# A change to a kernel

A Trainium2 kernel in raw Bass. Each change is traced through the code before it is run; then its result is given, and at the end why.

## The inputs

From the reference program:

~~~python
D_MODEL = 2048
BATCH = 1
SEQ = 256
DEPTH = 1
DEC_BATCH = 8
DEC_SEQ = 4
PAST_LEN = 2048
PAGE_SIZE = 128
MIX_WIDTH = D_MODEL
MLSTM_WIDTH = MIX_WIDTH // 2
MLSTM_HEADS = 4
MLSTM_HEAD_DIM = MLSTM_WIDTH // MLSTM_HEADS
MLSTM_CHUNK = 64
SSM_WIDTH = MIX_WIDTH - MLSTM_WIDTH
SSM_GROUP = 16
SSM_GROUPS = SSM_WIDTH // SSM_GROUP
SSM_STATE = 64
PLE_DIM = 256
PEER_HEADS = 8
PEER_KEYS = 128
PEER_EXPERTS = PEER_KEYS * PEER_KEYS
PEER_TOPK = 16
PEER_KEY_DIM = 128
PEER_BLOCK = 128
EPS = 1e-6
OFF_Q = 0
OFF_K = OFF_Q + MLSTM_WIDTH
OFF_V = OFF_K + MLSTM_WIDTH
OFF_O = OFF_V + MLSTM_WIDTH
OFF_I = OFF_O + MLSTM_WIDTH
OFF_F = OFF_I + MLSTM_HEADS
OFF_U = OFF_F + MLSTM_HEADS
IN_COLS = OFF_U + SSM_WIDTH
kernel_name = 'hymba_mlstm_s5_peer_decode_step'
~~~

The reference program's inputs, by name, type and shape:

~~~text
x_prompt: float32 [1, 256, 2048]
x_sample: float32 [8, 4, 2048]
state_mlstm_C: float32 [1, 8, 4, 256, 256]
state_mlstm_n: float32 [1, 8, 4, 256]
state_mlstm_m: float32 [1, 8, 4]
state_ssm_re: float32 [1, 8, 64, 64]
state_ssm_im: float32 [1, 8, 64, 64]
p_prompt: float32 [1, 1, 256, 256]
p_sample: float32 [1, 8, 4, 256]
norm_mix: float32 [1, 2048]
w_in: float32 [1, 2048, 5128]
b_igate: float32 [1, 4]
b_fgate: float32 [1, 4]
mlstm_norm: float32 [1, 1024]
ssm_A_re: float32 [1, 64, 64]
ssm_A_im: float32 [1, 64, 64]
ssm_B_re: float32 [1, 64, 64, 16]
ssm_B_im: float32 [1, 64, 64, 16]
ssm_C_re: float32 [1, 64, 16, 64]
ssm_C_im: float32 [1, 64, 16, 64]
ssm_D: float32 [1, 64, 16]
ssm_log_dt: float32 [1, 64]
w_glu: float32 [1, 1024, 1024]
b_glu: float32 [1, 1024]
w_out: float32 [1, 2048, 2048]
norm_ffn: float32 [1, 2048]
peer_w_q: float32 [1, 2048, 1024]
peer_keys: float32 [1, 8, 2, 128, 64]
peer_u: float32 [1, 16384, 2048]
peer_v: float32 [1, 16384, 2048]
norm_ple: float32 [1, 2048]
w_ple_gate: float32 [1, 2048, 2048]
w_ple_proj: float32 [1, 256, 2048]
norm_final: float32 [2048]
~~~

## The kernel

This version passes the check below. Parts that the changes do not touch are left out, as marked.

~~~python
from contextlib import ExitStack
import itertools
import math
import concourse.bass as bass
from concourse import mybir
F32 = mybir.dt.float32
F32R = mybir.dt.float32r
U32 = mybir.dt.uint32
ALU = mybir.AluOpType
ACT = mybir.ActivationFunctionType
AX = mybir.AxisListType
P = 128
D = 2048
KD = D // P
TP, NB, NS = 256, 8, 4
# ... lines 16 to 31 left out
O_Z = 2 * NJ * T
# ... lines 33 to 48 left out
    def do(self, ins, sem=None):
        s = self.chain if sem is None else sem
        ins.then_inc(s, 1)
        self.n[s.name] = self.n.get(s.name, 0) + 1
        self.open[s.name] = s
    def settle(self):
        for name, s in self.open.items():
            n = self.n[name]
            if self.per is not None:
                i, per = self.per
                self.eng.wait_ge(s, i * per.get(name, 0) + n)
            else:
                self.eng.wait_ge(s, n)
        self.open = {}
# ... lines 63 to 70 left out
def build(nc, ins, outs):
    ctx = ExitStack()
    with ctx:
        def sb(name, shape, dt=F32):
# ... lines 75 to 80 left out
        def sem(name):
            if name not in sems:
                sems[name] = ctx.enter_context(nc.semaphore(name))
            return sems[name]
# ... lines 85 to 104 left out
        banks = ctx.enter_context(nc.psum_tensor("ps", [P, 4096], F32))
        ps = [banks[:, 512 * i:512 * (i + 1)] for i in range(8)]
# ... lines 107 to 117 left out
        natural = [ring[:, 0, 2048 * s:2048 * s + 2048] for s in range(2)]
        part_h = alias("part_h", ring_at + 16384, 4, 512)
        part_l = alias("part_l", ring_at + 16384 + 8192, 4, 512)
        act_h = alias("act_h", sb_at["gel"], 2, TP)
        act_l = alias("act_l", sb_at["ex3"], 2, TP)
        identr = alias("identr", sb_at["m0"], P)
        def wk(off, *shape):
            n = math.prod(shape)
            ap = work[:, off:off + n]
            if len(shape) == 2:
                ap = ap.rearrange("p (a b) -> p a b", b=shape[1])
            elif len(shape) == 3:
                ap = ap.rearrange("p (a b c) -> p a b c", b=shape[1], c=shape[2])
            return ap
# ... lines 132 to 137 left out
        xin = wk(O_Z, 3, D)
# ... lines 139 to 167 left out
        def dve_squares(v, n, added):
            acc, sq, before = nT[:, 0, :], nT[:, 1, :], n // 2
            def one(i, c, s):
                h = low[:, ds(i * (2 * T) + c * T, T)]
                v.wait_ge(sem(added), i * 2 + (c + 1))
                if isinstance(i, int) and (i, c) == (0, 0):
                    v.tensor_tensor(acc, h, h, ALU.mult).then_inc(sem("acc_done"), 1)
# ... lines 175 to 178 left out
                v.tensor_tensor(acc, acc, sq, ALU.add).then_inc(sem("acc_done"), 1)
# ... lines 180 to 212 left out
        def dve_norm(v, o, n, high=None, lo=None):
            v.wait_ge(sem("ss_done"), n + 1)
            o.do(v.tensor_scalar(rs[:], ps[7][:, 0:T], 1.0 / D, EPS, ALU.mult, ALU.add), sem("ms_ready"))
# ... lines 216 to 231 left out
        def act_norm_high(act, o, n, high, beside=None):
            for k in range(KD):
# ... lines 234 to 236 left out
                o.do(act.copy(high[:, k, :], gel[:, k % 2, :]), sem("n_high"))
# ... lines 238 to 271 left out
        def tile_pair(sp, name, src, i):
            base = TRIPLE[name][0]
            for s in range(2):
# ... lines 275 to 278 left out
                sp.dma_start(natural[s].rearrange("p (k n) -> p k n", n=P), src(i, s)).then_inc(sem(f"nat_in{s}"), 16)
# ... lines 280 to 311 left out
        def high_parts(act, o, name, evac, per, only_first=False, ahead=False):
            base, _ = TRIPLE[name]
            def quarter(i, c, s, head):
                act.wait_ge(sem(f"nat_in{s}"), i * 16 + 16 * ((base + c) // 2 + 1))
                for q in range(4):
# ... lines 317 to 319 left out
                    o.do(act.copy(part_h[:, q, :], natural[s][:, 512 * k:512 * k + 512]), sem("high_done"))
# ... lines 321 to 325 left out
        def low_parts(v, o, name, bank, evac, per, only_first=False, ahead=False):
            base, _ = TRIPLE[name]
            def quarter(i, c, s, head):
                for q in range(4):
                    v.wait_ge(sem("high_done"), i * 8 + (4 * (base + c) + q + 1))
                    k = part_of(name, q)
                    src = natural[s][:, 512 * k:512 * k + 512] if bank is None else bank(q)
# ... lines 333 to 341 left out
        def dve_s5_setup(v, o):
# ... lines 343 to 381 left out
            o.do(v.tensor_tensor(t, fre, fim, ALU.add))
# ... lines 383 to 386 left out
            o.do(v.tensor_scalar(k, are, 1.0, None, ALU.subtract))
# ... lines 388 to 393 left out
            o.do(v.tensor_tensor(fre, fre, c, ALU.add))
            o.do(v.tensor_tensor(fim, fim, k, ALU.subtract))
# ... lines 396 to 400 left out
            o.do(v.tensor_scalar(rows8, ps[5][0:8, 0:T], gb8[:, 0:1], None, ALU.add), sem("gate_copied"))
# ... lines 402 to 410 left out
            for q, op in ((0, ALU.subtract), (1, ALU.add)):
# ... lines 412 to 417 left out
        def cmul_add(v, o, dst, a, src, tmp):
            o.do(v.tensor_tensor(tmp[0], a[0], src[0], ALU.mult))
            o.do(v.tensor_tensor(tmp[1], a[1], src[1], ALU.mult))
            o.do(v.tensor_tensor(tmp[2], a[0], src[1], ALU.mult))
            o.do(v.tensor_tensor(tmp[3], a[1], src[0], ALU.mult))
            o.settle()
            o.do(v.tensor_tensor(dst[0], dst[0], tmp[0], ALU.add))
            o.do(v.tensor_tensor(dst[1], dst[1], tmp[2], ALU.add))
            o.settle()
            o.do(v.tensor_tensor(dst[0], dst[0], tmp[1], ALU.subtract))
            o.do(v.tensor_tensor(dst[1], dst[1], tmp[3], ALU.add))
            o.settle()
        def cmul(v, o, dst, a, src, tmp):
            o.do(v.tensor_tensor(tmp[0], a[0], src[0], ALU.mult))
            o.do(v.tensor_tensor(tmp[1], a[1], src[1], ALU.mult))
            o.do(v.tensor_tensor(tmp[2], a[0], src[1], ALU.mult))
            o.do(v.tensor_tensor(tmp[3], a[1], src[0], ALU.mult))
            o.settle()
            o.do(v.tensor_tensor(dst[0], tmp[0], tmp[1], ALU.subtract))
            o.do(v.tensor_tensor(dst[1], tmp[2], tmp[3], ALU.add))
            o.settle()
        CMUL = 8
        def dve_s5_scan(v, o):
# ... lines 441 to 449 left out
            smp = [s[:, :, TP:T].rearrange("p j (b s) -> p s j b", s=NS) for s in st]
            s0 = [s0T[:, q, :].rearrange("p (b j) -> p j b", j=NJ) for q in range(2)]
            aB = [bc(x, NB) for x in a]
            for s in range(NS):
                src = s0 if s == 0 else [x[:, s - 1] for x in smp]
                cmul_add(v, o, [x[:, s] for x in smp], aB, src, [t[:, :, 0:NB] for t in tS])
            chk = [s[:, :, 0:TP].rearrange("p j (k t) -> p t j k", t=CH) for s in st]
# ... lines 457 to 462 left out
            end = [s[:, :, CH - 1:TP:CH] for s in st]
# ... lines 464 to 479 left out
            for q in range(2):
                o.do(v.tensor_copy(send[:, q, 0, :], st[q][:, :, TP - 1]))
                o.do(v.tensor_copy(send[:, q, 1:1 + NB, :],
                                   st[q][:, :, TP + NS - 1:T:NS].rearrange("p j b -> p b j")))
# ... lines 484 to 510 left out
        def smp4(x):
            return x[:, :, TP:T].rearrange("p h (b s) -> p h b s", s=NS)
# ... lines 513 to 516 left out
        def sp_mlstm(sp):
            sp.wait_ge(sem("sout_ready"), 1)
            for q, (a, b) in enumerate(((5, 10), (6, 11))):
# ... lines 520 to 558 left out
        def pe_mlstm(pe):
# ... lines 560 to 563 left out
            for g in range(12):
                arr, rest = divmod(g, 6)
                i, half = divmod(rest, 2)
# ... lines 567 to 569 left out
                for j in range(4):
                    m = pe.transpose(ps[g % 4][0:n, j * P:(j + 1) * P],
                                     zT[:, 8 + 8 * arr + 4 * half + j, t0:t0 + n], ident[:])
# ... lines 573 to 575 left out
            for q, row in enumerate((rI, r7)):
                for i, (t0, n) in enumerate(TOK):
# ... lines 578 to 584 left out
            def products_with_q(h):
# ... lines 586 to 594 left out
                for c in range(2):
                    m = pe.matmul(ps[0][0:TS, 384:384 + TS], ks[c][:, TP:T], qs[c][:, TP:T], start=(c == 0), stop=(c == 1))
# ... lines 597 to 607 left out
            for h in range(H):
# ... lines 609 to 613 left out
                def both(bank, lhs, before):
# ... lines 615 to 618 left out
                    return pe.matmul(bank[:, TP:T], lhs(2), S[0:TS, 384:416], start=False, stop=True)
                def den_before(bank):
                    for c in range(2):
                        pe.matmul(bank[:, TP:T], ones[:], qn[:, 2 + c, hs, :], start=(c == 0), stop=False)
                both(ps[1], lambda i: ones[0:TOK[i][1], :], den_before).then_inc(sem("den_done"), 1)
                for e in range(2):
                    c0 = h * DH + e * P
                    def num_before(bank):
                        pe.wait_ge(sem("qc_copied"), h + 1)
                        pe.matmul(bank[:, TP:T], nbs[0:TS, e * P:(e + 1) * P], ident[0:TS, 0:TS], start=True, stop=False)
# ... lines 629 to 662 left out
        def act_mlstm(act, o):
            act.wait_ge(sem("n0_done"), 1)
            o.do(act.copy(n0T.rearrange("p a b c -> p (a b c)"), ps[4][:, 0:64]), sem("n0_copied"))
            for g in range(12):
                arr, rest = divmod(g, 6)
                i, half = divmod(rest, 2)
# ... lines 669 to 671 left out
                o.do(act.copy(dst[0:n, i, 512 * half:512 * half + 512], ps[g % 4][0:n, 0:512]), sem("tok_copied"))
            act.wait_ge(sem("m_ready"), 1)
            o.settle()
            o.do(act.activation(r2, r6, ACT.Exp, scale=-1.0))
            o.do(act.activation(w0, w0, ACT.Exp))
            o.do(act.activation(r7, r7, ACT.Exp), sem("wk_ready"))
            def weights_of(h):
                S = S_[h % 2]
                act.wait_ge(sem("sarg_ready"), h + 1)
                o.do(act.activation(S[:, 0:384], S[:, 0:384], ACT.Exp, scale=-1.0))
                o.do(act.activation(S[0:TS, 384:416], S[0:TS, 384:416], ACT.Exp, scale=-1.0), sem("sexp_ready"))
                act.wait_ge(sem("qc_done"), h + 1)
                o.do(act.copy(nbs[0:TS, :], ps[4][0:TS, 0:DH]), sem("qc_copied"))
            weights_of(0)
            for h in range(H):
                act.wait_ge(sem("pc_done"), h + 1)
                o.do(act.copy(pC[:, 2 * h:2 * h + 2, :], ps[4][:, 0:512].rearrange("p (a b) -> p a b", a=2)),
# ... lines 689 to 700 left out
            o.do(act.copy(nrow[0:72, :], ps[5][0:72, 0:P]), sem("nrow_copied"))
        def split_mix(v, o, c0, n, name):
# ... lines 703 to 706 left out
            for c in range(c0, c0 + n):
                o.do(v.tensor_tensor(mix_l[:, c, :], mix[:, c, :], mix_h[:, c, :].bitcast(F32), ALU.subtract), sem(name))
        def dve_gate_rows(v, o):
# ... lines 710 to 714 left out
            o.do(v.scalar_tensor_tensor(flat(rF), flat(rF), 0.0, flat(r2), ALU.min, ALU.subtract))
            o.settle()
            o.do(v.memset(r7[:, :, 0:1], 0.0))
            o.do(v.memset(r7[:, :, TP:T:NS], 0.0))
            o.settle()
            o.do(v.tensor_tensor_scan(flat(r3), flat(r7), flat(rF), 0.0, ALU.mult, ALU.add))
            o.settle()
            o.do(v.tensor_tensor(flat(rI), flat(rI), flat(r3), ALU.subtract))
            o.do(v.tensor_scalar(flat(r7), flat(r7), 1.0, -NEG, ALU.subtract, ALU.mult))
# ... lines 724 to 727 left out
            first = r4[:, :, TP:T:NS]
            o.do(v.tensor_tensor(first, first, m0b.rearrange("p b h -> p h b"), ALU.max))
            o.settle()
            o.do(v.tensor_tensor_scan(flat(r5), flat(r7), flat(r4), 0.0, ALU.add, ALU.max))
            o.settle()
            o.do(v.tensor_tensor(flat(r6), flat(r3), flat(r5), ALU.add))
            w4 = w0.rearrange("p h (b s) -> p h b s", s=NS)
            o.do(v.tensor_tensor(w4, bc(m0b.rearrange("p b h -> p h b"), NS), smp4(r5), ALU.subtract))
            o.do(v.tensor_tensor(r7[:, :, 0:TP], rI[:, :, 0:TP], r5[:, :, TP - 1:TP].to_broadcast([P, H, TP]),
                                 ALU.subtract))
            o.do(v.tensor_tensor(smp4(r7), smp4(rI), smp4(r5)[:, :, :, NS - 1:NS].to_broadcast([P, H, NB, NS]),
                                 ALU.subtract))
            o.settle()
            o.do(v.tensor_copy(mrow[0:1, 0:4], r6[0:1, :, TP - 1]), sem("m_ready"))
            v.wait_ge(sem("bc_done"), 8)
            o.do(v.tensor_copy(mrow[0:1, 4:36].rearrange("p (b h) -> p b h", h=H),
                               r6[0:1, :, TP + NS - 1:T:NS].rearrange("p h b -> p b h")), sem("mrow_ready"))
        def dve_mlstm(v, o):
# ... lines 746 to 761 left out
            def weights_of(h):
# ... lines 763 to 765 left out
                for i, (lo, hi, t0) in enumerate(((0, 256, 0), (256, 384, 128), (384, 416, TP))):
                    n = TOK[i][1]
                    o.do(v.tensor_scalar(S[0:n, lo:hi], r5[0:n, h, t0:t0 + hi - lo], cols[0:n, 4 * i + h:4 * i + h + 1],
                                         0.0, ALU.subtract, ALU.max), sem("sarg_ready") if i == 2 else None)
                qs = zT[:, 2 * h:2 * h + 2, TP:T]
# ... lines 771 to 797 left out
            for h in range(H):
# ... lines 799 to 808 left out
                for b in range(NB):
                    v.wait_ge(sem("cn_done"), NB * h + b + 1)
                    cs = CR[h % 2][:, b].rearrange("p a b -> p (a b)")
                    o.do(v.scalar_tensor_tensor(cs, cs, w0[:, h, NS * b + NS - 1:NS * b + NS],
                                                ps[6 + b % 2][:, 0:512], ALU.mult, ALU.add), sem("cn_read"))
# ... lines 814 to 816 left out
                o.do(v.tensor_tensor(ncol[:, 1:9, h, :], ntmp, ps[5][:, 2:18].rearrange("p (c b) -> p b c", c=2),
                                     ALU.add), sem("nc_read"))
# ... lines 819 to 823 left out
                o.do(v.tensor_scalar(rs[:], ps[1][:, 0:T], 1.0 / DH, EPS, ALU.mult, ALU.add), sem("hms_ready"))
# ... lines 825 to 845 left out
        iF = wk(9832, 2, 2 * TK)
        eq = wk(9896, 2, 2 * TK, TK)
# ... lines 848 to 854 stand in the diff
        e12 = wk(X + NI, 2, NI)
        gt = wk(X + 3 * NI, 1, NI)[:, 0, :]
        val = wk(X + 4 * NI, 1, NI)[:, 0, :]
# ... lines 858 to 862 left out
        ohB = [wk(O_OH + 1024 * s + 512, 4, P) for s in range(2)]
        far = gel[:].rearrange("p a t -> p (a t)")[:, 0:512].rearrange("p (a k) -> p a k", k=P)
# ... lines 865 to 875 stand in the diff
        vh = alias("v_high", ring_at + 16384, 2, 1024)
        vl = alias("v_low", ring_at + 16384 + 8192, 2, 1024)
        otok = wk(19700, 2, D)
        COLS = [slice(0, P), slice(P, 2 * P), slice(2 * P, NI)]
        def sp_peer(sp):
# ... lines 881 to 898 stand in the diff
            def onehots(g, js):
                s, t = g % 2, 4 * g
                if g >= 2:
                    pool.wait_ge(sem("g_done"), g - 1)
                for j in js:
# ... lines 904 to 913 stand in the diff
                if 0 <= k < 64 and k % 2 == 0:
                    onehots(k // 2, range(4))
            pool.wait_ge(sem("ex3_copied"), 8)
# ... lines 917 to 930 stand in the diff
        def pe_peer(pe):
            pe.wait_ge(sem("key_in"), 16)
# ... lines 933 to 953 left out
            def tokens(bank, of):
                for k in range(KD):
# ... lines 956 to 960 left out
                    if k % 4 == 3:
                        m.then_inc(sem("c_done"), 1)
            pe.wait_ge(sem("ffn_copied"), 1)
            pe.wait_ge(sem("scr_copied"), 16)
# ... lines 965 to 971 stand in the diff
                pe.wait_ge(sem("oh_pool"), g + 1)
                if g < 32:
# ... lines 974 to 978 left out
                for j in range(4):
                    m = pe.matmul(ps[2 + s][:, j * P:(j + 1) * P], ohA[s][:, j, :], ohB[s][:, j, :], start=True, stop=True)
# ... lines 981 to 987 stand in the diff
                m.then_inc(sem("ex3_done"), 1)
                for g in range(32 * i, 32 * i + 32):
                    spread(g)
            pe.wait_ge(sem("g_copied"), 64)
            def tile(b, slot, first, last):
                for hf in range(2):
# ... lines 994 to 996 left out
                    for i in range(2):
                        a_h, a_l = (a[:, slot, i * P:(i + 1) * P] for a in (act_h, act_l))
                        for a in (a_h, a_l):
                            for c in range(2):
                                pe.matmul(ps[4 * i + 2 * hf + c], a, vh[:, hf, 512 * c:512 * c + 512],
                                          start=first and a is a_h, stop=False)
                    pe.wait_ge(sem("vl_done"), b * 2 + (hf + 1))
                    for i in range(2):
                        for c in range(2):
                            m = pe.matmul(ps[4 * i + 2 * hf + c], act_h[:, slot, i * P:(i + 1) * P],
# ... lines 1007 to 1010 left out
            with pe.Fori(1, PK // 2 - 1) as i:
                tile(i * 2, 0, False, False)
# ... lines 1013 to 1019 stand in the diff
                pe.wait_ge(sem("o_copied1"), c + 1)
                if k % 4 >= 2:
# ... lines 1022 to 1025 left out
                pe.matmul(bank[:, TP:T], acc[:, k * P:(k + 1) * P], sel, start=True, stop=True).then_inc(sem("turned"), 1)
        def act_peer(act, o):
            def copy_q(i, c, s):
                act.wait_ge(sem("q_used"), i * 8 + 4 * (TRIPLE["wq"][0] + c + 1))
                o.do(act.copy(work[:, ds(i * (2 * T) + c * T, T)], ps[4 + s][:, 0:T]), sem("tile_freed"))
            high_parts(act, o, "wq", copy_q, {"tile_freed": 2}, ahead=True)
            o.do(act.copy(identr, ident[:]), sem("ffn_copied"))
            act.wait_ge(sem("tile_freed"), sum(TRIPLE["wq"]))
            o.do(act.copy(qS, qpT[:, :, TP:T].unsqueeze(2).to_broadcast([P, PH, 4, TS])), sem("ffn_copied"))
            for g in range(2):
                act.wait_ge(sem("key_done"), g + 1)
                o.do(act.copy(keyT[:, 4 * g:4 * g + 4, :], ps[g][:, 0:512].rearrange("p (a b) -> p a b", b=P)),
                     sem("key_copied"))
            for i in range(2):
                for b in range(4):
                    act.wait_ge(sem("scr_done"), 4 * i + b + 1)
                    dst = scr[i].rearrange("p (h c) k -> p h c k", c=2)[:, 4 * (b // 2):4 * (b // 2) + 4, b % 2, :]
                    o.do(act.copy(dst, ps[4 * i + b][:, 0:512].rearrange("p (h k) -> p h k", k=PK)), sem("scr_copied"))
            for b in range(4):
                act.wait_ge(sem("scr_done"), 8 + b + 1)
                for r in range(2):
                    q = 2 * (b // 2) + r
                    dst = scr[2][TS * q:TS * (q + 1)].rearrange("p (h c) k -> p h c k", c=2)[:, :, b % 2, :]
                    o.do(act.copy(dst, ps[b][TS * q:TS * (q + 1), 256 * r:256 * r + 256].rearrange("p (h k) -> p h k", k=PK)),
                         sem("scr_copied"))
# ... lines 1051 to 1064 stand in the diff
                o.do(act.mul(nkey[:, COLS[i]], ps[i][:, P:2 * P], -1.0), sem("ex3_copied"))
            def onehots(g):
                s, t = g % 2, 4 * g
# ... lines 1068 to 1070 left out
                o.settle()
                if g >= 2:
                    act.wait_ge(sem("g_done"), g - 1)
# ... lines 1074 to 1083 stand in the diff
            for g in range(32):
# ... lines 1085 to 1091 stand in the diff
            o.settle()
# ... lines 1093 to 1105 stand in the diff
                    o.do(act.copy(vh[:, hf, :], natural[b % 2][:, 1024 * hf:1024 * hf + 1024]), sem("vh_done"))
                    if hf == 0 and b + 1 < PK:
                        gates_high(b + 1)
            act.wait_ge(sem("v_done"), 2 * PK)
            for c in range(4):
                o.do(act.copy(otok[:, 0, 512 * c:512 * c + 512], ps[c]), sem("o_copied0"))
        def dve_peer(v, o):
            low_parts(v, o, "wq", None, None, {}, ahead=True)
            rest = iter(range(NG))
            made = [0]
# ... lines 1116 to 1124 stand in the diff
                for half in range(2):
                    for a in range(m):
                        o.do(v.max(vals[:, a, 8 * half:8 * half + 8], src[:, a, :]))
                        beside()
                    o.settle()
                    for a in range(m):
                        o.do(v.max_index(places[:, a, 8 * half:8 * half + 8], vals[:, a, 8 * half:8 * half + 8], src[:, a, :]))
                        if half == 0:
                            o.do(v.match_replace(src[:, a, :], vals[:, a, 0:8], src[:, a, :], -3.0e38))
                        beside()
                    o.settle()
            def pick(src, at, beside):
                best16(src, 4, tv, ti, beside)
                o.do(v.tensor_copy(tf, ti))
                t4 = tv.rearrange("p (h c) r -> p h c r", c=2)
                o.do(v.tensor_tensor(cand, bc(t4[:, :, 0, :], TK), t4[:, :, 1:2, :].to_broadcast([P, 2, TK, TK]), ALU.add))
# ... lines 1141 to 1143 left out
                o.do(v.tensor_tensor(gt[:, cs].rearrange("p (h r) -> p h r", r=TK), vs,
                                     vs[:, :, 0:1].to_broadcast([P, 2, TK]), ALU.subtract))
                for c, (op, k) in enumerate(((ALU.logical_shift_right, 4), (ALU.bitwise_and, 15))):
# ... lines 1147 to 1161 left out
                o.do(v.tensor_reduce(e12[:, :, cs], eq, AX.X, ALU.add))
                o.settle()
                o.do(v.scalar_tensor_tensor(idx[:, cs], e12[:, 0, cs], float(PK), e12[:, 1, cs], ALU.mult, ALU.add),
                     sem("idx_ready"))
            def softmax(i):
                cs = COLS[i]
# ... lines 1168 to 1181 stand in the diff
            def every(n):
                def beside():
                    if next(count) % n == n - 1:
                        dots(made[0] + 1)
                return beside
            o.do(v.tensor_reduce(sel, ident[:].rearrange("p (g t) -> p t g", t=TS), AX.X, ALU.add))
            for q in range(4):
                v.wait_ge(sem("scr_copied"), 2 * (q // 2) + 2)
                pick(scr[0][:, 4 * q:4 * q + 4, :], 2 * TK * q, every(3) if q else lambda: None)
# ... lines 1191 to 1198 stand in the diff
                if q == 2:
                    gated(0)
            v.wait_ge(sem("scr_copied"), 16)
            pick(scr[2], 2 * P, every(2))
            dots(NG - 16)
            softmax(1)
            softmax(2)
            dots(NG)
# ... lines 1207 to 1214 left out
                    o.do(v.tensor_scalar(ohA[s][:, j, :], iota[:], ex3[:, 0, t + j:t + j + 1], ex3[:, 2, t + j:t + j + 1],
                                         ALU.is_equal, ALU.mult), sem("oh_dve") if j else None)
# ... lines 1217 to 1234 stand in the diff
                    o.do(v.tensor_tensor(vl[:, hf, :], natural[b % 2][:, 1024 * hf:1024 * hf + 1024],
                                         vh[:, hf, :].bitcast(F32), ALU.subtract), sem("vl_done"))
                if b % 2 == 1 and b // 2 < NS_:
# ... lines 1238 to 1240 left out
                if 74 <= b < 74 + NS_:
# ... lines 1242 to 1245 left out
            for k in range(KD):
                v.wait_ge(sem("turned"), k + 1)
                h = hT[:, k, :]
                o.do(v.tensor_tensor(h, h, ps[k // 4 + 4 * (k % 2)][:, 0:T], ALU.add), sem("pv_added"))
            o.settle()
        proj = wk(0, 2, D)
        pN = wk(4096, 3, PLE)
        pT = wk(4864, 2, T)
        yout = wk(8192, 3, D)
        def sp_tail(sp):
            w = ins["w_ple_gate"][0].rearrange("(k p) n -> p k n", p=P)
            sp.wait_ge(sem("v_done"), 2 * PK)
            for i, (t0, n) in enumerate(TOK):
                src = ins["p_prompt"][0, 0, t0:t0 + n, :] if i < 2 else ins["p_sample"][0].rearrange("b s d -> (b s) d")
                sp.dma_start(pN[0:n, i, :], src).then_inc(sem("p_in"), 16)
            for s in range(2):
                sp.dma_start(natural[s].rearrange("p (k n) -> p k n", n=P), w[:, :, s * P:(s + 1) * P]).then_inc(
                    sem(f"nat_in{s}"), 16)
            sp.dma_start(proj, ins["w_ple_proj"][0].rearrange("(k p) n -> p k n", p=P)).then_inc(sem("proj_in"), 16)
            with sp.Fori(1, KD // 2) as i:
                for s in range(2):
                    sp.wait_ge(sem("low_done"), i * 8 + 4 * (TRIPLE["gate"][0] + s - 1))
                    sp.dma_start(natural[s].rearrange("p (k n) -> p k n", n=P), w[:, :, ds(i * 256 + s * P, P)]).then_inc(
                        sem(f"nat_in{s}"), 16)
            for i, (t0, n) in enumerate(TOK):
# ... lines 1271 to 1275 left out
        def pe_tail(pe):
            pe.wait_ge(sem("p_in"), 48)
            pe.wait_ge(sem("pv_added"), 16)
            for i, (t0, n) in enumerate(TOK):
# ... lines 1280 to 1310 left out
        def act_tail(act, o):
            act.wait_ge(sem("pt_done"), 1)
            for c in range(2):
                o.do(act.copy(pT[:, c, :], ps[c][:, 0:T]), sem("pt_copied") if c else None)
            act.wait_ge(sem("pv_added"), 16)
            act_norm(act, 2, lambda: high_parts(act, o, "gate", None, {}, only_first=True))
            def copy_e(c):
                act.wait_ge(sem("e_done"), c + 1)
                o.do(act.copy(eT[:, c, :], ps[4 + c % 2][:, 0:T]), sem("e_copied"))
# ... lines 1320 to 1327 left out
            for g in range(0, 12, 2):
# ... lines 1329 to 1331 left out
                o.do(act.copy(yout[0:n, i, 512 * q:512 * q + 512], ps[g % 4][0:n, 0:512]), sem("y_out0"))
        def dve_tail(v, o):
# ... lines 1334 to 1337 left out
            def gated(i, c, s):
# ... lines 1339 to 1343 left out
                o.do(v.tensor_tensor(h, h, e, ALU.add), sem("h_added"))
# ... lines 1345 to 1354 left out
        block = ctx.enter_context(nc.Block())
        @block.sync
# ... lines 1357 to 1363 stand in the diff
                               ("mlstm_norm", 8), ("b_glu", 8)):
                a = ins[name] if name == "norm_final" else ins[name][0]
                sp.dma_start(vrow[at:at + rows, :], a.rearrange("(r p) -> r p", p=P)).then_inc(v, 16)
                at += rows
# ... lines 1368 to 1370 left out
            def weights(name, src, c0):
                base, nb, kt = STREAM[name]
                w = src.rearrange("(k p) n -> p k n", p=P)
                first = 0
                if base == 0:
# ... lines 1376 to 1378 left out
                    first = 1
                with sp.Fori(first, nb // 2) as i:
# ... lines 1381 to 1387 left out
            for q, name in enumerate(AB):
                sp.dma_start(r32[0:NJ, q, :], ins[name][0].rearrange("(j g) p -> j (g p)", g=2)).then_inc(s5, 16)
            sp.dma_start(dtr[0:NJ, :], ins["ssm_log_dt"][0].rearrange("(j g) -> j g", g=2)).then_inc(s5, 16)
            for q, name in enumerate(("re", "im")):
# ... lines 1392 to 1438 left out
        def _(pe):
            pe.wait_ge(sem("const_ready"), 1)
            for g in range(12):
# ... lines 1442 to 1448 stand in the diff
                    m = pe.transpose(ps[g % 4][:, j * n:(j + 1) * n],
                                     xin[0:n, i, (4 * q + j) * P:(4 * q + j + 1) * P], ident[0:n, 0:n])
# ... lines 1451 to 1473 left out
            for g in range(8):
                src, q, half = [Bbd, Cbd][g // 4], (g // 2) % 2, g % 2
# ... lines 1476 to 1478 left out
                for j in range(4):
                    u = 4 * half + j
# ... lines 1481 to 1531 left out
        def _(act):
            o_act.eng = act
            o = o_act
            for g in range(0, 12, 2):
# ... lines 1536 to 1538 left out
                o.do(act.copy(hT[:, 4 * q:4 * q + 4, t0:t0 + n],
                              ps[g % 4][:, 0:4 * n].rearrange("p (a b) -> p a b", b=n)), sem("xt_copied0"))
            act.wait_ge(sem("vec_done"), 1)
            o.do(act.copy(gv[:], ps[4][:, 0:88]), sem("vec_copied"))
# ... lines 1543 to 1546 left out
            o.do(act.activation(dtr[0:NJ, :], dtr[0:NJ, :], ACT.Exp), sem("dt_ready"))
            def copy_tiles(name, dst, fn=None):
                base, nb, kt = STREAM[name]
                def one(i, b, peeled=False):
                    act.wait_ge(sem("mm_done"), i * 4 + (2 * base + b + 1))
                    src = ps[b][:, 0:T]
                    d = dst[:, b, :] if peeled else dst[:, ds(i * 4 + b, 1), :]
                    if not peeled:
                        src = src.unsqueeze(1)
                    o.do(act.copy(d, src), sem("mm_freed"))
# ... lines 1557 to 1563 left out
            o.do(act.activation(r32[0:NJ, 4, :], r32[0:NJ, 2, :], ACT.Exp))
# ... lines 1565 to 1568 left out
            o.do(act.copy(s0T, ps[6][:, 0:512].rearrange("p (a b) -> p a b", a=2)), sem("s0_copied"))
            for g in range(8):
                dst = [BT, CT][g // 4][(g // 2) % 2]
                half = g % 2
                act.wait_ge(sem("bct_done"), g + 1)
                o.do(act.copy(dst[:, 4 * half:4 * half + 4, :],
                              ps[4 + g % 4][:, 0:512].rearrange("p (a b) -> p a b", b=P)), sem("bct_copied"))
            for j in range(NJ):
                act.wait_ge(sem("bu_done"), 2 * j + 1)
                o.do(act.copy(st[0][:, j, :], ps[4 + 2 * (j % 2)][:, 0:T]), sem("bu_copied0"))
            copy_tiles("z", zT)
            for u in range(8):
                act.wait_ge(sem("y_sum"), u + 1)
                o.do(act.activation(uT[:, u, :], uT[:, u, :], ACT.Gelu_apprx_tanh), sem("yg_ready"))
            o.settle()
            act.wait_ge(sem("send_done"), 1)
            o.do(act.copy(sout[0:NJ, 0:2, :], ps[6][0:NJ, 0:2 * P].rearrange("p (a b) -> p a b", b=P)))
            o.do(act.copy(sout[:, 2:6, :], ps[7][:, 0:512].rearrange("p (a b) -> p a b", b=P)), sem("sout_ready"))
            for r in range(8):
                act.wait_ge(sem("bc_done"), r + 1)
                o.do(act.copy(exf[:, r, :], ps[4 + r % 4][:, 0:T]), sem("bc_copied"))
# ... lines 1590 to 1592 left out
            o.do(act.activation(r2, r2, ACT.Exp, scale=-1.0))
# ... lines 1594 to 1611 left out
        def _(v):
# ... lines 1613 to 1629 left out
            for u in range(8):
                v.wait_ge(sem("y_done"), u + 1)
                o.do(v.scalar_tensor_tensor(uT[:, u, :], uT[:, u, :], gv[:, 80 + u:81 + u], ps[4 + u % 2][:, 0:T],
                                            ALU.mult, ALU.add), sem("y_sum"))
# ... lines 1634 to 1640 left out
            def add(i, c, s):
                v.wait_ge(sem("q_used"), i * 8 + (4 * c + 4))
                h = low[:, ds(i * (2 * T) + c * T, T)]
                o.do(v.tensor_tensor(h, h, ps[4 + s][:, 0:T], ALU.add), sem("tile_freed"))
                squares(i, c, s)
            low_parts(v, o, "out", None, add, {"tile_freed": 2}, ahead=True)
# ... lines 1647 to 1655 left out
_OUTS = [(1, TP, D), (NB, NS, D),
         (1, 1, H, DH, DH), (1, 1, H, DH), (1, 1, H), (1, 1, G, SP_), (1, 1, G, SP_),
         (1, NB, H, DH, DH), (1, NB, H, DH), (1, NB, H), (1, NB, G, SP_), (1, NB, G, SP_)]
def kernel(**inputs):
# ... lines 1660 to 1664 left out
    for name in _INS:
        a = np.ascontiguousarray(inputs[name])
        arrays[f"in_{name}"] = a
        ins[name] = nc.dram_tensor(f"in_{name}", a.shape, mybir.dt.from_np(a.dtype), kind="ExternalInput").ap()
    outs = [nc.dram_tensor(f"out_{i}", shape, F32, kind="ExternalOutput").ap() for i, shape in enumerate(_OUTS)]
# ... lines 1670 to 1672 left out
~~~

## The check

Each version is built for the chip and then run in the instruction-level simulator with its race detector on. The run must end, and the outputs must be finite and agree with the reference within bounds. A version can fail by a data race, a semaphore race, a deadlock, NaN or inf, wrong values, a read of memory that it has not written, or a refusal by the build. The simulator fills memory that was never written with NaN and refuses most reads of bytes that still belong to an earlier tile.

## Change 1, to the kernel above

~~~diff
--- before.py
+++ after.py
@@ -848,7 +848,7 @@
         fs_h = alias("fs_h", work_at + 4 * 10944, KD, 4, TS)
         fs_l = alias("fs_l", work_at + 4 * 12992, KD, 4, TS)
         qS = wk(15040, PH, 4, TS)
-        dense = wk(0, P, TP)
+        dense = wk(0, 2, P, P)
         X = P * TP
         NI = 2 * P + 2 * TK
         idx = work[:, X:X + NI].bitcast(U32)
@@ -865,11 +865,25 @@
         nkey = rs
         cS = low[:, KD * T:KD * T + D]
         rows = [ring[:, s // 2, 2048 * (s % 2):2048 * (s % 2) + 2048] for s in range(4)] + [low[:, KD * T + D:KD * T + 2 * D]]
+        rows += [wk(27648 + D, 1, D)[:, 0, :], wk(18000 + D, 1, D)[:, 0, :]]
         NR = len(rows)
+        ctok = [wk(27648, 1, D)[:, 0, :], wk(18000, 1, D)[:, 0, :]]
+        prod = wk(22704, 1, D)[:, 0, :]
         srow = [rows[4], wk(O_OH, 1, D)[:, 0, :]]
         acc = cS
         cT = [banks[:, 0:D], banks[:, D:2 * D]]
         NG = 2 * P
+        def on_pool(k):
+            return k % 4 == 3 and 11 <= k < P + 48
+        by_dve, by_pool = [0], [0]
+        for k in range(NG):
+            by_dve.append(by_dve[-1] + (not on_pool(k)))
+            by_pool.append(by_pool[-1] + on_pool(k))
+        def wait_row_read(e, k):
+            if on_pool(k):
+                e.wait_ge(sem("prod_ready"), by_pool[k + 1])
+            else:
+                e.wait_ge(sem("dot_done"), by_dve[k + 1])
         NS_ = TS
         u_rows, v_rows = ins["peer_u"][0], ins["peer_v"][0]
         v_v = v_rows.rearrange("(a b) d -> a b d", b=PK)
@@ -881,18 +895,20 @@
             sp.wait_ge(sem("q_used"), 4 * KD)
             sp.dma_start(keyn, ins["peer_keys"][0].rearrange("h c k d -> k (h c) d")).then_inc(sem("key_in"), 16)
             for s in range(2):
-                sp.wait_ge(sem("dot_done"), NG - NG % NR + s - (NR if NG % NR <= s else 0) + 1)
-                sp.dma_start(natural[s], v_v[:, s, :]).then_inc(sem(f"v_in{s}"), 16)
+                wait_row_read(sp, NG - 1 - (NG - 1 - s) % NR)
+                sp.dma_start(natural[s], v_v[:, s, :]).then_inc(sem(f"nat_row_in{s}"), 16)
             with sp.Fori(1, PK // 2) as i:
                 for s in range(2):
                     sp.wait_ge(sem("vl_done"), i * 4 + (2 * s - 2))
                     sp.dma_start(natural[s], v_v[:, ds(i * 2 + s, 1), :].rearrange("a b d -> a (b d)")).then_inc(
-                        sem(f"v_in{s}"), 16)
+                        sem(f"nat_row_in{s}"), 16)
         def pool_peer(pool):
             def gather(n):
                 pool.wait_ge(sem("idx_ready"), n // 32 + 1)
                 if n >= NR:
-                    pool.wait_ge(sem("dot_done"), n - NR + 1)
+                    wait_row_read(pool, n - NR)
+                elif n == NR - 1:
+                    pool.wait_ge(sem("c_done"), 12)
                 pool.indirect_dma_start(rows[n % NR], None, u_rows,
                                         bass.IndirectOffsetOnAxis(ap=idx[:, n:n + 1], axis=0)).then_inc(
                     sem(f"g_in{n % NR}"), 16)
@@ -904,10 +920,21 @@
                     m = pool.tensor_scalar(ohA[s][:, j, :], iota[:], ex3[:, 0, t + j:t + j + 1], ex3[:, 2, t + j:t + j + 1],
                                            ALU.is_equal, ALU.mult)
                 m.then_inc(sem("oh_pool"), 1)
+            def products(k):
+                if k < 0 or not on_pool(k):
+                    return
+                pool.wait_ge(sem(f"g_in{k % NR}"), 16 * (k // NR + 1))
+                if by_pool[k] == 0:
+                    pool.wait_ge(sem("cs_copied"), 12)
+                else:
+                    pool.wait_ge(sem("pool_sum"), by_pool[k])
+                pool.tensor_tensor(prod, rows[k % NR], ctok[k // P], ALU.mult).then_inc(sem("prod_ready"), 1)
             for n in range(P):
                 gather(n)
+                products(n - 4)
             for n in range(P, NG):
                 gather(n)
+                products(n - 4)
                 k = n - P - 52
                 if k == 0:
                     pool.wait_ge(sem("ex3_copied"), 4)
@@ -917,14 +944,12 @@
             for g in range(32, 64):
                 onehots(g, (2, 3))
             pool.wait_ge(sem("g_done"), 64)
-            pool.wait_ge(sem("dot_done"), NG)
+            pool.wait_ge(sem("dot_done"), by_dve[NG])
             pool.wait_ge(sem("idx_ready"), 9)
-            for half, (table, done) in enumerate(((u_rows, "s_dot"), (v_rows, "s_added"))):
+            for half, table in enumerate((u_rows, v_rows)):
                 for j in range(NS_):
-                    if j >= 2:
-                        pool.wait_ge(sem(done), j - 1)
-                    elif half:
-                        pool.wait_ge(sem("s_dot"), NS_ - 1 + j)
+                    if half or j >= 2:
+                        pool.wait_ge(sem("s_used"), NS_ * half + j - 1)
                     pool.indirect_dma_start(srow[j % 2], None, table,
                                             bass.IndirectOffsetOnAxis(ap=idx[:, NG + j:NG + j + 1], axis=0)).then_inc(
                         sem(f"s_in{j % 2}"), 16)
@@ -965,7 +990,7 @@
             tokens(0, lambda k: (ffn_h[:, k, 0:P], ffn_l[:, k, 0:P]))
             pe.wait_ge(sem("ffn_copied"), 4)
             tokens(4, lambda k: (flat(fs_h[:, k]), flat(fs_l[:, k])))
-            pe.wait_ge(sem("cs_copied"), 4)
+            pe.wait_ge(sem("cs_copied"), 8)
             tokens(4, lambda k: (ffn_h[:, k, P:2 * P], ffn_l[:, k, P:2 * P]))
             def spread(g):
                 s = g % 2
@@ -981,7 +1006,7 @@
                 m.then_inc(sem("g_done"), 1)
             for i in range(2):
                 pe.wait_ge(sem("val_ready"), i + 1)
-                pe.wait_ge(sem("dot_done"), P * (i + 1))
+                pe.wait_ge(sem("dot_done"), by_dve[P * (i + 1)])
                 for q in range(3):
                     a = e12[:, q, COLS[i]] if q < 2 else val[:, COLS[i]]
                     m = pe.transpose(ps[i][:, q * P:(q + 1) * P], a, ident[:])
@@ -1013,7 +1038,7 @@
                 tile(i * 2 + 1, 1, False, False)
             tile(PK - 2, 0, False, False)
             tile(PK - 1, 1, False, True)
-            pe.wait_ge(sem("s_added"), NS_)
+            pe.wait_ge(sem("s_used"), 2 * NS_)
             for k in range(KD):
                 c = k // 4
                 pe.wait_ge(sem("o_copied0"), c + 1)
@@ -1051,14 +1076,27 @@
             for a, to in ((ffn_h, fs_h), (ffn_l, fs_l)):
                 o.do(act.copy(to, a[:, :, TP:T].bitcast(F32).unsqueeze(2).to_broadcast([P, KD, 4, TS])), sem("ffn_copied"))
             for b in range(4):
+                act.wait_ge(sem("c_done"), b + 1)
+                o.do(act.copy(ctok[0][:, 512 * b:512 * b + 512], ps[b]), sem("cs_copied"))
+            for b in range(4):
                 act.wait_ge(sem("c_done"), 4 + b + 1)
                 o.do(act.copy(cS[:, 512 * b:512 * b + 512], ps[4 + b]), sem("cs_copied"))
+            for b in range(4):
+                act.wait_ge(sem("c_done"), 8 + b + 1)
+                o.do(act.copy(ctok[1][:, 512 * b:512 * b + 512], ps[4 + b]), sem("cs_copied"))
+            def sums(first, upto):
+                for k in range(first, upto):
+                    if on_pool(k):
+                        act.wait_ge(sem("prod_ready"), by_pool[k + 1])
+                        o.do(act.activation(prod, prod, ACT.Copy, accum_out=val[:, k:k + 1]), sem("pool_sum"))
             def softmax_exp(i, groups):
                 act.wait_ge(sem("idx_ready"), groups)
-                o.do(act.activation(gt[:, COLS[i]], gt[:, COLS[i]], ACT.Exp), sem("vexp_ready"))
-            def values(i):
-                act.wait_ge(sem("dot_done"), P * (i + 1))
-                o.do(act.activation(val[:, COLS[i]], val[:, COLS[i]], ACT.Gelu_apprx_tanh), sem("gelu_done"))
+                o.do(act.activation(gt[:, COLS[i]], gt[:, COLS[i]], ACT.Exp), sem("act_gates"))
+            def gelu(i):
+                act.wait_ge(sem("dot_done"), by_dve[P * (i + 1)])
+                o.settle()
+                o.do(act.activation(val[:, COLS[i]], val[:, COLS[i]], ACT.Gelu_apprx_tanh), sem("act_gates"))
+            def tables(i):
                 act.wait_ge(sem("ex3_done"), i + 1)
                 for q in range(3):
                     o.do(act.copy(ex3[:, q, COLS[i]], ps[i][:, q * P:(q + 1) * P]), sem("ex3_copied"))
@@ -1074,10 +1112,14 @@
                 o.do(act.activation(ohB[s], far, ACT.Relu, scale=-1.0, bias=1.0), sem("oh_act"))
             def copy_gates(g):
                 act.wait_ge(sem("g_done"), g + 1)
-                o.do(act.copy(dense[:, :, 4 * g:4 * g + 4], ps[2 + g % 2].rearrange("p (t k) -> p k t", k=P)),
+                o.do(act.copy(dense[:, g // 32, :, 4 * (g % 32):4 * (g % 32) + 4], ps[2 + g % 2].rearrange("p (t k) -> p k t", k=P)),
                      sem("g_copied"))
+            sums(0, 64)
             softmax_exp(0, 4)
-            values(0)
+            sums(64, P)
+            gelu(0)
+            sums(P, NG)
+            tables(0)
             softmax_exp(1, 8)
             softmax_exp(2, 9)
             onehots(0)
@@ -1085,7 +1127,8 @@
                 if g < 31:
                     onehots(g + 1)
                 copy_gates(g)
-            values(1)
+            gelu(1)
+            tables(1)
             for g in range(32, 64):
                 copy_gates(g)
             act.wait_ge(sem("g_copied"), 64)
@@ -1093,13 +1136,13 @@
             def gates_high(b):
                 if b >= 2:
                     act.wait_ge(sem("v_done"), 2 * b - 2)
-                o.do(act.copy(act_h[:, b % 2, :], dense[:, b, :]), sem("ah_done"))
+                o.do(act.copy(act_h[:, b % 2, :].rearrange("p (i t) -> p i t", t=P), dense[:, :, b, :]), sem("ah_done"))
             gates_high(0)
             for b in range(PK):
                 if b == 70:
-                    act.wait_ge(sem("s_dot"), NS_)
-                    o.do(act.activation(val[:, COLS[2]], val[:, COLS[2]], ACT.Gelu_apprx_tanh), sem("gelu_done"))
-                act.wait_ge(sem(f"v_in{b % 2}"), 16 * (b // 2 + 1))
+                    act.wait_ge(sem("s_used"), NS_)
+                    o.do(act.activation(val[:, COLS[2]], val[:, COLS[2]], ACT.Gelu_apprx_tanh), sem("act_gates"))
+                act.wait_ge(sem(f"nat_row_in{b % 2}"), 16 * (b // 2 + 2))
                 for hf in range(2):
                     if b >= 1:
                         act.wait_ge(sem("v_done"), 2 * b + hf - 1)
@@ -1116,9 +1159,11 @@
             def dots(upto):
                 for k in itertools.islice(rest, max(0, upto - made[0])):
                     made[0] += 1
+                    if on_pool(k):
+                        continue
                     v.wait_ge(sem(f"g_in{k % NR}"), 16 * (k // NR + 1))
                     if k % P == 0:
-                        v.wait_ge(sem("c_done"), 4 + 8 * (k // P))
+                        v.wait_ge(sem("cs_copied"), 4 + 8 * (k // P))
                     o.do(v.tensor_tensor_reduce(rows[k % NR], rows[k % NR], cT[k // P], 1.0, 0.0, ALU.mult, ALU.add,
                                                 val[:, k:k + 1]), sem("dot_done"))
             def best16(src, m, vals, places, beside):
@@ -1168,14 +1213,14 @@
                 m = (cs.stop - cs.start) // TK
                 g = gt[:, cs].rearrange("p (h r) -> p h r", r=TK)
                 at = slice(PH * i, PH * i + m)
-                v.wait_ge(sem("vexp_ready"), i + 1)
+                v.wait_ge(sem("act_gates"), (1, 3, 4)[i])
                 o.do(v.tensor_reduce(gsum[:, 0, at], g, AX.X, ALU.add))
                 o.settle()
                 o.do(v.reciprocal(gsum[:, 1, at], gsum[:, 0, at]))
                 o.settle()
                 o.do(v.tensor_tensor(g, g, bc(gsum[:, 1, at], TK), ALU.mult))
             def gated(i):
-                v.wait_ge(sem("gelu_done"), i + 1)
+                v.wait_ge(sem("act_gates"), (2, 5, 6)[i])
                 o.settle()
                 o.do(v.tensor_tensor(val[:, COLS[i]], val[:, COLS[i]], gt[:, COLS[i]], ALU.mult), sem("val_ready"))
             count = itertools.count()
@@ -1191,8 +1236,8 @@
             v.wait_ge(sem("scr_copied"), 8)
             for q in range(2):
                 pick(scr[1][:, 4 * q:4 * q + 4, :], P + 2 * TK * q, every(1))
+            dots(P)
             softmax(0)
-            dots(P)
             for q in range(2, 4):
                 dots(made[0] + 4)
                 pick(scr[1][:, 4 * q:4 * q + 4, :], P + 2 * TK * q, every(2))
@@ -1217,18 +1262,19 @@
             def sample_dot(j):
                 v.wait_ge(sem(f"s_in{j % 2}"), 16 * (j // 2 + 1))
                 o.do(v.tensor_tensor_reduce(srow[j % 2], srow[j % 2], cS, 1.0, 0.0, ALU.mult, ALU.add,
-                                            val[:, NG + j:NG + j + 1]), sem("s_dot"))
+                                            val[:, NG + j:NG + j + 1]), sem("s_used"))
             def sample_add(j):
                 v.wait_ge(sem(f"s_in{j % 2}"), 16 * (NS_ // 2 + j // 2 + 1))
                 a = val[:, NG + j:NG + j + 1]
                 o.settle()
                 if j == 0:
-                    o.do(v.tensor_scalar(acc, srow[0], a, None, ALU.mult), sem("s_added"))
+                    o.do(v.tensor_scalar(acc, srow[0], a, None, ALU.mult), sem("s_used"))
                 else:
-                    o.do(v.scalar_tensor_tensor(acc, srow[j % 2], a, acc, ALU.mult, ALU.add), sem("s_added"))
+                    o.do(v.scalar_tensor_tensor(acc, srow[j % 2], a, acc, ALU.mult, ALU.add), sem("s_used"))
             for b in range(PK):
                 v.wait_ge(sem("ah_done"), b + 1)
-                o.do(v.tensor_tensor(act_l[:, b % 2, :], dense[:, b, :], act_h[:, b % 2, :].bitcast(F32), ALU.subtract),
+                o.do(v.tensor_tensor(act_l[:, b % 2, :].rearrange("p (i t) -> p i t", t=P), dense[:, :, b, :],
+                                     act_h[:, b % 2, :].bitcast(F32).rearrange("p (i t) -> p i t", t=P), ALU.subtract),
                      sem("al_done"))
                 for hf in range(2):
                     v.wait_ge(sem("vh_done"), 2 * b + hf + 1)
@@ -1357,7 +1403,7 @@
         def _(sp):
             for i, (t0, n) in enumerate(TOK):
                 src = ins["x_prompt"][0, t0:t0 + n, :] if i < 2 else ins["x_sample"].rearrange("b s d -> (b s) d")
-                sp.dma_start(xin[0:n, i, :], src).then_inc(sem(f"x_in{i}"), 16)
+                sp.dma_start(xin[0:n, i, :], src).then_inc(sem(f"nat_row_in{i}"), 16)
             v = sem("vec_in")
             at = 0
             for name, rows in (("norm_mix", 16), ("norm_ffn", 16), ("norm_ple", 16), ("norm_final", 16),
@@ -1442,7 +1488,7 @@
                 i, q = divmod(g, 4)
                 n = TOK[i][1]
                 if q == 0:
-                    pe.wait_ge(sem(f"x_in{i}"), 16)
+                    pe.wait_ge(sem(f"nat_row_in{i}"), 16)
                 if g >= 4:
                     pe.wait_ge(sem(f"xt_copied{g % 2}"), (g - 4) // 2 + 1)
                 for j in range(4):
~~~

### Trace

1. The diff in order.
 - `dense` becomes `wk(0, 2, P, P)`.
 - `rows` gains work 29696..31744 and 20048..22096, so NR is 7. `ctok` sits at 27648 and 18000, `prod` at 22704..24752.
 - `on_pool`, `by_dve`, `by_pool` and `wait_row_read` are new.
 - SP: v rows move from `v_in` to `nat_row_in`, with new row waits.
 - Pool: the gather waits change, `products` is added, and the sample gathers use `s_used`.
 - PE: `cs_copied` 8, `by_dve` counts, `s_used` 64.
 - ACT: `ctok` copies, `sums`, a split `values`, `act_gates`, the new dense indexing, `nat_row_in` at b//2+2.
 - DVE: skips pool rows, waits `cs_copied`, `act_gates` tuples, `dots(P)` before `softmax(0)`, `s_used`, three-dimensional gate views.
 - Start: `x_in` becomes `nat_row_in`.

2. Shapes of `dense`. 2·128·128 = 32768 = X, the old size, and `wk` handles three dims. `copy_gates` writes `dense[:, g // 32, :, 4*(g%32):...]`, [P,128,4], from `"p (t k) -> p k t"`, also [P,128,4]. g=31 ends at token 128 of half 0; g=32 starts half 1. `dense[:, :, b, :]` is [P,2,P] and `act_h` is split with t=P. Token order is kept on both ACT and DVE.

3. Do the new buffers collide with dense? Half 0 is 0..16384 and every new buffer starts at 18000 or above, so g<32 cannot touch them. g=32 follows `gelu(1)`, which waits `dot_done` for `by_dve[256]`; `pool_sum` is settled before that, in `onehots(0)`. Each pool product is before its `prod_ready`, on which ACT waited. Gathers to rows 5 and 6 were awaited by their readers. Ordered. Half 0 also held pick temporaries (iF 9832, eq to 10920): ACT passes `softmax_exp(2, 9)` before `copy_gates(0)`, after the last `idx_ready`.

4. Do the new buffers collide with ffn_h, ffn_l or scr? Their definitions are left out. The new code treats 18000..27648 as overlapping ffn: gather 6 waits `c_done` 12, the first product waits `cs_copied` 12, which is later. ctok[1] chunk b is written after `c_done` 8+b+1, when PE may still read later k. If ffn_h starts at O_Z = 2·32·288 = 18432, chunk 0 (to 18512) touches k=0, chunk 3 (to 20048) reaches k=5; `c_done` 12 covers all k, and chunk 2 (to 19536) stays in k≤3. Safe under that layout. Two such arrays end at 18432+9216 = 27648, exactly where ctok[0] begins. Scr, tv and cand are unseen; no guess.

5. PSUM. tokens(0) fills banks 0-3 and ACT copies bank b after `c_done` b+1. DVE would collide with ACT reads there, but dot 0 waits `cs_copied` 4. The sample tokens use banks 4-7, copied as counts 5..8; PE's next tokens wait 8. Those are read as 9..12; DVE at k=128 waits 4+8 = 12. PE transposes into ps[0] wait for `dot_done` `by_dve[128]`; products never read PSUM, so Pool is legal here.

6. Row reuse. Gather 11 writes row 4. Gather 15 waits k=8's dot; then product 11 waits `g_in4` ≥ 32 (11//7+1 = 2). Gather 18 rewrites row 4 and waits `prod_ready` ≥ by_pool[12] = 1. Product 15 waits `pool_sum` ≥ 1 before overwriting `prod`, which ACT read and wrote in place. One `g_in` increment is in flight per slot, since a regather follows the reader. For SP: s=0 gives 255-255%7 = 252, slot 0; s=1 gives 255-254%7 = 253, slot 1. Both belong to DVE.

7. Could Pool, ACT and DVE lock?
 - `softmax(0)` wants `act_gates` 1, after sums(0,64): product 63 follows gather 67, whose wait is row 60. DVE has already finished `dots(P)`.
 - During `dots(P)` gather 127 needs product 122 or earlier summed; ACT passes `softmax_exp(0,4)` since `idx_ready` 4 is present.
 - `gated(0)` wants count 2: product 127 follows gather 131, which needs `idx_ready` 5 and row 124. Present.
 - tables(0) follows sums(P,NG). The last pool k is 175, issued at n=179. Pool's `ex3_copied` 4 wait comes at n=180, just after. No cycle. The remaining rows up to 175 need DVE dots through 172, and gather 179 needs `idx_ready` 6; DVE proceeds through q=3, scr[2] and `dots(NG - 16)`.
 - Yet is there a loop: DVE's `dots(NG - 16)` needs gathers beyond 184, where Pool's onehots(2) waits `g_done` 1? By then `idx_ready` 9 has been given, so ACT can run onehots(0). Before that, DVE's `made` count within picks includes pool rows and is unchanged by the diff. The printed beside calls give about 24 per pick, hence 128+4+12+4+12+12 = 172, below 185; left-out lines may add a few.

8. `act_gates` order on ACT: exp0=1, gelu0=2, exp1=3, exp2=4, gelu1=5, gelu2=6. DVE waits (1,3,4) and (2,5,6). Equal. DVE calls softmax(1) before gelu1 is needed; gelu1's own wait on DVE is for `dots(NG)`.

9. Values. `val[:, k]` comes from `accum_out` of a Copy over `prod`, the fp32 sum the DVE computes elsewhere. Columns are disjoint. `gelu` settles the open `pool_sum` before reading, the read-after-write on one engine that needs a semaphore. `on_pool` indices are used consistently in `dots`, `products` and `sums`.

10. `s_used`. Half 0, j=2 waits 1. Half 1: j=0 waits 31 (j=30, slot 0), j=1 waits 32, j=2 waits 33 = first add. All 64 increments are DVE's, in order. PE waits 64, ACT waits 32 at b=70. Right.

11. `nat_row_in{i}`: the x loads give 16 each; v tiles b=0 and 1 wait 32, b=126 waits 16·65, which is 1 + 64 loads. PE's early wait at 16 long precedes the second increment, through the row-read waits. Slot 2 is used only at the start. Semaphores: four added (prod_ready, pool_sum, g_in5, g_in6), and x_in, v_in, s_dot/s_added, vexp/gelu shed four; the total is steady.

12. Engine rules: Pool multiplies SBUF operands only, on the same partitions. The Trainium skill's GPSIMD reference warns about a Pool instruction reading partitions another core wrote; this elementwise product does not. Its VectorE port contention costs time only.

13. Weighing. No printed line yields a fault. The riskiest access is row 6, prod and ctok[1] over ffn storage, closed by `pool.wait_ge(sem("c_done"), 12)`, `cs_copied` 12 and, for ctok[1] chunk b, `c_done` 8+b+1. Row 5 and ctok[0] rest on unseen layout. The forecast is a pass, with doubt left for those addresses.

Verdict before the run: it passes the check (chance of passing: 82 in 100).

### Result

The version passed the check. It also gave the right result on a Trainium2 chip.

## Why change 1 passed

A near version failed with a data race:

~~~text
PsumBankConflict: PSUM bank conflict (core 0): DVE READ(ps) and the earlier Activation READ(ps) both use PSUM bank 0, partitions 0-31, and nothing orders them: the earlier instruction is Activation instruction #318 and engine DVE is only synchronized with Activation instructions through #311.
Prior Instruction I-6083 : ACT TensorCopy wait:S[c_done]>=12 out=[dt.float32@work_set+18000:[[36864, 128], [1, 512]]] in=[dt.float32@ps_set:[[4096, 128], [1, 512]]]  update:S[cs_copied]++1
[cut]
~~~

From that version to this one (the hunks that bear on the fault; 5 others are left out):

~~~diff
--- before.py
+++ after.py
@@ -866,7 +866,7 @@
         cS = low[:, KD * T:KD * T + D]
         rows = [ring[:, s // 2, 2048 * (s % 2):2048 * (s % 2) + 2048] for s in range(4)] + [low[:, KD * T + D:KD * T + 2 * D]]
-        rows += [wk(27648 + D * i, 1, D)[:, 0, :] for i in range(2)]
+        rows += [wk(27648 + D, 1, D)[:, 0, :], wk(18000 + D, 1, D)[:, 0, :]]
         NR = len(rows)
-        ctok = [wk(18000 + D * i, 1, D)[:, 0, :] for i in range(2)]
+        ctok = [wk(27648, 1, D)[:, 0, :], wk(18000, 1, D)[:, 0, :]]
         prod = wk(22704, 1, D)[:, 0, :]
         srow = [rows[4], wk(O_OH, 1, D)[:, 0, :]]
@@ -989,5 +991,5 @@
             pe.wait_ge(sem("ffn_copied"), 4)
             tokens(4, lambda k: (flat(fs_h[:, k]), flat(fs_l[:, k])))
-            pe.wait_ge(sem("cs_copied"), 4)
+            pe.wait_ge(sem("cs_copied"), 8)
             tokens(4, lambda k: (ffn_h[:, k, P:2 * P], ffn_l[:, k, P:2 * P]))
             def spread(g):
@@ -1075,10 +1077,12 @@
                 o.do(act.copy(to, a[:, :, TP:T].bitcast(F32).unsqueeze(2).to_broadcast([P, KD, 4, TS])), sem("ffn_copied"))
             for b in range(4):
+                act.wait_ge(sem("c_done"), b + 1)
+                o.do(act.copy(ctok[0][:, 512 * b:512 * b + 512], ps[b]), sem("cs_copied"))
+            for b in range(4):
                 act.wait_ge(sem("c_done"), 4 + b + 1)
                 o.do(act.copy(cS[:, 512 * b:512 * b + 512], ps[4 + b]), sem("cs_copied"))
-            act.wait_ge(sem("c_done"), 12)
-            for i in range(2):
-                for b in range(4):
-                    o.do(act.copy(ctok[i][:, 512 * b:512 * b + 512], ps[4 * i + b]), sem("cs_copied"))
+            for b in range(4):
+                act.wait_ge(sem("c_done"), 8 + b + 1)
+                o.do(act.copy(ctok[1][:, 512 * b:512 * b + 512], ps[4 + b]), sem("cs_copied"))
             def sums(first, upto):
                 for k in range(first, upto):
@@ -1157,5 +1164,5 @@
                     v.wait_ge(sem(f"g_in{k % NR}"), 16 * (k // NR + 1))
                     if k % P == 0:
-                        v.wait_ge(sem("c_done"), 4 + 8 * (k // P))
+                        v.wait_ge(sem("cs_copied"), 4 + 8 * (k // P))
                     o.do(v.tensor_tensor_reduce(rows[k % NR], rows[k % NR], cT[k // P], 1.0, 0.0, ALU.mult, ALU.add,
                                                 val[:, k:k + 1]), sem("dot_done"))
~~~

The easiest place to break is two engines reading one PSUM bank. The new `ctok` copies make ACT read banks that DVE reads through `cT[k // P]` in `dots`. In the near version DVE's first dot waited only for `c_done` 4, while ACT copied `ps[0]` to `ctok[0]`, at work 18000, after `c_done` 12. Nothing put the copy before or after the first dots.

The message shows this. DVE READ(ps) meets an earlier Activation READ(ps) on bank 0, and I-6083, listed as the prior instruction, writes `work_set+18000` after `c_done>=12`. The second instruction is cut, so its being a dot is likely.

Here ACT fills `ctok[0]` first (`cs_copied` 1 to 4), then `cS` (5 to 8), then `ctok[1]` (9 to 12). DVE waits `v.wait_ge(sem("cs_copied"), 4 + 8 * (k // P))`: 4 before banks 0 to 3, 12 before banks 4 to 7. PE waits `cs_copied` 8 before refilling banks 4 to 7.

The early copy had to leave 18000, because by the trace's inferred layout it would overwrite `ffn_h` still to be read; `ctok[0]` moved to 27648. The deciding rule is the message's, and the Trainium skill's PSUM page agrees: ACT and DVE reads of one bank and quadrant collide on silicon too.

The trace in hindsight. The forecast was right. Step 5 decided it: it saw that DVE "would collide with ACT reads there" and closed it with `cs_copied` 4 and 12, although step 13 ranked storage reuse as riskier.

Step 7 has two slips. "gather 127 needs product 122 or earlier summed": it waits for DVE's row 120, and the last product ahead of it is 119. "The printed beside calls give about 24 per pick": `best16` with m=4 prints 2·(4+4) = 16; the call that could add the rest is left out, so 172 is partly a guess.

Step 4's ffn layout was inferred from left-out lines. The pass leaves no simulator fault from the unseen layout of row 5 and `ctok[0]`.

To carry over. When a change adds a second engine's read of PSUM banks, check that the two engines' reads are ordered with each other, as here by the existing reader's wait on the new reader's completion count, since two reads of one bank and quadrant also conflict.
